# A change to a kernel

A Trainium2 kernel in Tile. Each change is traced through the code before it is run; then its result is given, and at the end why.

## The inputs

From the reference program:

~~~python
D_MODEL = 1024
BATCH = 1
SEQ = 1024
DEPTH = 1
PLE_DIM = 256
NSA_HEADS = 8
NSA_GROUPS = 2
NSA_HPG = NSA_HEADS // NSA_GROUPS
HEAD_DIM = 64
CMP_LEN = 32
CMP_STRIDE = 16
CMP_HIDDEN = 256
SEL_LEN = 64
SEL_TOP = 16
WINDOW = 512
Q_BLOCK = 128
FORCE_SCORE = 1e4
CONV_CH = 512
CONV_WIDTH = 31
D_FF = 2816
FFN_CONV_WIDTH = 3
EPS = 1e-6
NEG = -1e30
NSA_Q = NSA_HEADS * HEAD_DIM
NSA_KV = 3 * 2 * NSA_GROUPS * HEAD_DIM
NSA_GATE = 3 * NSA_HEADS
CONV_IN = 2 * CONV_CH
MERGE = 2 * D_MODEL
N_IN = NSA_Q + NSA_KV + NSA_GATE + CONV_IN + MERGE
IN_SPLITS = (NSA_Q, NSA_Q + NSA_KV, NSA_Q + NSA_KV + NSA_GATE, NSA_Q + NSA_KV + NSA_GATE + CONV_IN)
kernel_name = "hybrid_nsa_conformer_convffn_ple"
_drawn_inputs = setup_inputs
def setup_inputs(seed: int = 0) -> dict:
    key = jax.random.key(seed)
    ks = jax.random.split(key, 32)
    f32 = jnp.float32
    def nrm(k, shape, fan_in):
        return jax.random.normal(k, shape, f32) * (fan_in ** -0.5)
    def gain(k, shape):
        return 1.0 + 0.05 * jax.random.normal(k, shape, f32)
    def small(k, shape):
        return 0.02 * jax.random.normal(k, shape, f32)
    L = DEPTH
    return {
        "x": jax.random.normal(ks[0], (BATCH, SEQ, D_MODEL), f32),
        "p": jax.random.normal(ks[1], (DEPTH, BATCH, SEQ, PLE_DIM), f32),
        "g_mix": gain(ks[2], (L, D_MODEL)),
        "w_in": nrm(ks[3], (L, D_MODEL, N_IN), D_MODEL),
        "cmp_pos_k": small(ks[4], (L, CMP_LEN, HEAD_DIM)),
        "cmp_pos_v": small(ks[5], (L, CMP_LEN, HEAD_DIM)),
        "w_cmp_k1": nrm(ks[6], (L, CMP_LEN * HEAD_DIM, CMP_HIDDEN), CMP_LEN * HEAD_DIM),
        "w_cmp_k2": nrm(ks[7], (L, CMP_HIDDEN, HEAD_DIM), CMP_HIDDEN),
        "w_cmp_v1": nrm(ks[8], (L, CMP_LEN * HEAD_DIM, CMP_HIDDEN), CMP_LEN * HEAD_DIM),
        "w_cmp_v2": nrm(ks[9], (L, CMP_HIDDEN, HEAD_DIM), CMP_HIDDEN),
        "w_o_nsa": nrm(ks[10], (L, NSA_Q, D_MODEL), NSA_Q),
        "conv_w": nrm(ks[11], (L, CONV_WIDTH, CONV_CH), CONV_WIDTH),
        "conv_b": small(ks[12], (L, CONV_CH)),
        "conv_ln_g": gain(ks[13], (L, CONV_CH)),
        "conv_ln_b": small(ks[14], (L, CONV_CH)),
        "w_conv_out": nrm(ks[15], (L, CONV_CH, D_MODEL), CONV_CH),
        "b_conv_out": small(ks[16], (L, D_MODEL)),
        "w_out": nrm(ks[17], (L, D_MODEL, D_MODEL), D_MODEL),
        "g_ffn": gain(ks[18], (L, D_MODEL)),
        "w_up": nrm(ks[19], (L, D_MODEL, 2 * D_FF), D_MODEL),
        "ffn_conv_w": nrm(ks[20], (L, FFN_CONV_WIDTH, 2 * D_FF), FFN_CONV_WIDTH),
        "ffn_conv_b": small(ks[21], (L, 2 * D_FF)),
        "w_down": nrm(ks[22], (L, D_FF, D_MODEL), D_FF),
        "g_ple": gain(ks[23], (L, D_MODEL)),
        "w_ple_gate": nrm(ks[24], (L, D_MODEL, D_MODEL), D_MODEL),
        "w_ple": nrm(ks[25], (L, PLE_DIM, D_MODEL), PLE_DIM),
        "g_final": gain(ks[26], (D_MODEL,)),
    }
def setup_inputs(seed=0):
    import zlib
    import numpy as np
    out = dict(_drawn_inputs(seed))
    spreads = {}
    factors = {'g_mix': 2.765,
     'cmp_pos_k': 23.535,
     'cmp_pos_v': 23.793,
     'conv_b': 4.653,
     'conv_ln_g': 2.965,
     'conv_ln_b': 8.0,
     'b_conv_out': 5.347,
     'ffn_conv_b': 3.941,
     'g_ple': 28.101}
    for name, (base, spread) in spreads.items():
        noise = np.random.default_rng([zlib.crc32(name.encode()), seed]).standard_normal(out[name].shape)
        drawn = base * np.exp(spread * noise) if base else spread * noise
        out[name] = __import__('jax').numpy.asarray(drawn.astype(out[name].dtype))
    for name, factor in factors.items():
        out[name] = (out[name] * factor).astype(out[name].dtype)
    return out
~~~

## The kernel

This version passes the check below. Parts that the changes do not touch are left out, as marked.

~~~python
from contextlib import ExitStack
import numpy as np
import concourse.bass as bass
import concourse.tile as tile
from concourse import mybir
from concourse._compat import with_exitstack
from concourse.masks import make_identity
F32 = mybir.dt.float32
F32R = mybir.dt.float32r
AF = mybir.ActivationFunctionType
ALU = mybir.AluOpType
AX = mybir.AxisListType
T = 1024
D = 1024
NF = 22
NEG = -1e30
EPS = 1e-6
C_CW = 0
C_CB = C_CW + 4 * 31
C_BO = C_CB + 4
C_FW = C_BO + 8
C_FB = C_FW + 44 * 3
C_PK = C_FB + 44
C_PV = C_PK + 16
C_GM = C_PV + 16
C_N = C_GM + 8
@with_exitstack
def tile_hybrid_block(ctx: ExitStack, tc: tile.TileContext, a: dict, out: bass.AP):
    nc = tc.nc
    PS = bass.MemoryType.PSUM
    const = ctx.enter_context(tc.tile_pool(name="const", bufs=1))
    small = ctx.enter_context(tc.tile_pool(name="small", bufs=4))
    wp = ctx.enter_context(tc.tile_pool(name="wp", bufs=2))
    dp = ctx.enter_context(tc.tile_pool(name="dp", bufs=1, space=bass.MemoryType.DRAM))
    cnt = [0]
    def nm(s):
        cnt[0] += 1
        return f"{s}{cnt[0]}"
    def pin(ins):
        return tc.keep_in_program_order(ins)
    class Pool:
        def __init__(self, name, bufs, **kw):
            self.stack = ExitStack()
            self.pool = self.stack.enter_context(tc.tile_pool(name=name, bufs=bufs, reuse_waits="tile", **kw))
        def __call__(self, shape, tag, dt=F32, **kw):
            return self.pool.tile(shape, dt, tag=tag, name=nm(tag), **kw)
        def close(self):
            self.stack.close()
    def weave(*lists):
        items = []
        for li, (l, lo, hi) in enumerate(lists):
            for j, f in enumerate(l):
                items.append((lo + (hi - lo) * (j + 0.5) / len(l), li, f))
        for _, _, f in sorted(items, key=lambda x: x[:2]):
            f()
    cv = const.tile([128, C_N], F32, name="cv")
    ident = const.tile([128, 128], F32, name="ident")
    make_identity(nc, ident)
    nhalf = const.tile([128, 32], F32, name="nhalf")[:, 0:1]
    nc.gpsimd.memset(nhalf, -0.5)
    order, pools = [], {"wp": wp}
    raws, made, raw_of, pair_of = [], [], {}, {}
    ahead = [2]
    lo_eng = [nc.vector]
    def w_fetch():
        while order and len(raws) < ahead[0]:
            key, src, n, pl, th, tl = order.pop(0)
            raw = wp.tile([128, n], F32, tag="wr", bufs=3, name=nm("wr"))
            nc.sync.dma_start(raw if len(src.shape) == 2 else raw.rearrange("p (c n) -> p c n", c=src.shape[1]), src)
            raws.append((key, raw, n, pl, th, tl))
    def w_split(after=None, before=None):
        w_fetch()
        if raws and raws[0][3] in pools:
            key, raw, n, pl, th, tl = raws.pop(0)
            hi = pools[pl].tile([128, n], F32R, tag=th, name=nm("wh"))
            lo = pools[pl].tile([128, n], F32R, tag=tl, name=nm("wl"))
            if before is not None:
                nc.gpsimd.tensor_copy(hi[:, 0:1], before)
            nc.scalar.activation(hi, raw, AF.Copy)
            if after is not None:
                nc.gpsimd.tensor_copy(lo.rearrange("p (c n) -> p c n", n=512)[:, :, 0], after.to_broadcast([128, n // 512]))
            for c0 in range(0, n, 512):
                cs = slice(c0, min(c0 + 512, n))
                lo_eng[0].tensor_tensor(lo[:, cs], raw[:, cs], hi[:, cs], op=ALU.subtract)
            raw_of[key] = raw
            made.append((key, (hi, lo)))
    def w_get(key):
        while not made:
            assert order or raws, key
            w_split()
        k, w = made.pop(0)
        assert k == key, (k, key)
        return w
    def add_w(key, src, n, pl="wp", th="wh", tl="wl"):
        order.append((key, src, n, pl, th, tl))
    def w_half(name, c):
        if c % 2 == 0:
            pair_of[name] = w_get((name, c // 2))
        return tuple(w[:, 512 * (c % 2):512 * (c % 2) + 512] for w in pair_of[name])
    def add_z(c):
        add_w(("z", c), a["w_z"][c], 1024)
    NDENSE, NFILL = 8, 6
    gate_chunks = list(range(16, 32))
# ... lines 104 to 108 left out
    for j, (k0, nk) in enumerate(((0, 3), (3, 3), (6, 2))):
        add_w(("v", j), a["w_v"][:, 280 * k0:280 * (k0 + nk)], 280 * nk, "qo", "q", "q")
    for c in [0, 1] + gate_chunks[NDENSE:NDENSE + NFILL] + [2, 3] + gate_chunks[NDENSE + NFILL:]:
        add_z(c)
    EARLY, NE = (3,), 4
    def add_pairs(name, src):
        for c in range(0, 8, 2):
            add_w((name, c // 2), src[c:c + 2].rearrange("c p n -> p c n"), 1024)
    add_pairs("co", a["w_co"])
    add_pairs("o", a["w_o"])
    def add_pw(js, *pool):
        held = None
        for j in js:
            if held != j // 2:
                add_w(("p", j // 2), a["p_t"][j // 2], 1024, *pool)
                held = j // 2
            add_w(("pl", j), a["w_pl"][j % 2], 1024, *pool)
    LATE = [j for j in range(4) if j not in EARLY]
    add_pw(LATE, "pp", "p", "p")
    add_w(("up", 0), a["w_up"][0], 1024, "wu")
    add_pw(EARLY)
    for j in range(1, NF):
        add_w(("up", j), a["w_up"][j], 1024)
    def split_psum(hi, lo, ps):
        nc.scalar.activation(hi, ps, AF.Copy)
        nc.vector.tensor_sub(lo, ps, hi)
    def mm(o, l, r, s, e):
        nc.tensor.matmul(o, l, r, start=s, stop=e, skip_group_check=True)
    def mm3(outs, wh, wl, movs, first, last):
        for j, (mh, ml) in enumerate(movs):
            mm(outs[j], wh, mh, first, False)
            mm(outs[j], wh, ml, False, False)
        for j, (mh, ml) in enumerate(movs):
            mm(outs[j], wl, mh, False, last)
    def rms_a(xt, gb, un):
        ss = small.tile([128, 1], F32, tag="ss", name=nm("ss"))
        nc.scalar.activation(un, xt, AF.Square, accum_out=ss)
        ms = small.tile([128, 1], F32, tag="ms", name=nm("ms"))
        nc.vector.tensor_scalar(ms, ss, 1.0 / D, EPS, op0=ALU.mult, op1=ALU.add)
        rs = small.tile([128, 1], F32, tag="rs", name=nm("rs"))
        nc.gpsimd.tensor_tensor(rs, ms, nhalf, op=ALU.pow)
        nc.vector.scalar_tensor_tensor(un, xt, rs, gb, op0=ALU.mult, op1=ALU.mult)
    psum = [Pool("ps1", 8, space=PS)]
    def tt_():
        return psum[0]([128, 512], "t")
    def tr4(src):
        pt = tt_().rearrange("p (k t) -> p k t", k=4)
        for k in range(4):
            nc.tensor.transpose(pt[:, k], src[:, 128 * k:128 * k + 128], ident)
        return pt
    def tr_split(src, dst, i):
        c0 = (i % 4) * 128
        pt = tr4(src)
        for kk in range(2):
            hi, lo = dst[kk]
            split_psum(hi[:, :, c0:c0 + 128], lo[:, :, c0:c0 + 128], pt[:, 2 * kk:2 * kk + 2])
    def bcast_row(pl, tag, idx, **kw):
        g = pl([128, D], tag, **kw)
        nc.scalar.dma_start(g, a["gains"][idx:idx + 1, :].partition_broadcast(128))
        return g
    def half_tiles(pl, tag, n):
        return [(pl([128, 2, 512], tag, F32R), pl([128, 2, 512], tag, F32R)) for _ in range(n)]
    gt_d = dp.tile([16, 128, T], F32, name="gt_d")
    bp_d = dp.tile([8, 128, T], F32, name="bp_d")
    pw_d = dp.tile([8, 128, D], F32, name="pw_d")
    kv_d = dp.tile([6, 128, T], F32, name="kv_d")
    y_d = dp.tile([8, 128, 512], F32, name="y_d")
    h_d = dp.tile([8, 128, D], F32, name="h_d")
    a_d = dp.tile([8, NF // 2, 128, 512], F32, name="a_d")
    o_d = dp.tile([4, 128, T], F32, name="o_d")
    ac = Pool("ac", 1, side="right")
    cw2 = ac([128, 172], "cw2")[:, 0:124]
    qo = Pool("qo", 6, side="right")
    pools["qo"] = qo.pool
    up_ = Pool("up", 16, side="right")
    kv = Pool("kv", 2)
    l2 = Pool("l2", 13)
    def s2(shape, dt=F32):
        return l2(shape, "s", dt)
# ... lines 188 to 190 left out
    def a_load(i):
        xs[i] = s2([128, D])
        nc.sync.dma_start(xs[i], a["x"][i * 128:(i + 1) * 128, :])
    def a_norm(i):
        ss = small.tile([128, 1], F32, tag="ss", name=nm("ss"))
        nc.scalar.activation(sq, xs[i], AF.Square, accum_out=ss)
        ms = small.tile([128, 1], F32, tag="ms", name=nm("ms"))
        nc.vector.tensor_scalar(ms, ss, 1.0 / D, EPS, op0=ALU.mult, op1=ALU.add)
        rs = small.tile([128, 1], F32, tag="rs", name=nm("rs"))
        nc.gpsimd.tensor_tensor(rs, ms, nhalf, op=ALU.pow)
        for n in range(2 if i < 4 else 1):
            cs = slice(512 * n, 512 * n + 512) if i < 4 else slice(0, D)
            nc.vector.tensor_scalar(xs[i][:, cs], xs[i][:, cs], rs, None, op0=ALU.mult)
        return rs
    def a_tr(i, pt, k):
        c0 = 128 * (i % 4)
        nc.tensor.transpose(pt[:, c0:c0 + 128], xs[i][:, 128 * k:128 * k + 128], ident)
    def a_out(th, pt, k):
        hi, lo = u[th][k // 2]
        g = cv[:, C_GM + k:C_GM + k + 1]
        nc.scalar.activation(hi[:, k % 2], pt, AF.Copy, scale=g)
        nc.vector.scalar_tensor_tensor(lo[:, k % 2], pt, g, hi[:, k % 2], op0=ALU.mult, op1=ALU.subtract)
    def zsteps(z, w, th, nk=8, src=None, split=1):
        wh, wl = w
        srcs = src or u
        def step(k):
            sl = slice(128 * k, 128 * k + 128)
            movs = []
            for h in th:
                hi, lo = srcs[h][k // 2]
                movs.append((hi[:, k % 2], lo[:, k % 2]))
            mm3([z[h] for h in th], wh[:, sl], wl[:, sl], movs, k == 0, k == nk - 1)
            if k == split:
                w_split()
# ... lines 225 to 227 left out
    def drain(n):
        for _ in range(n):
            if bg:
                bg.pop(0)()
    def run(steps, rate=0.0):
        for f in steps:
            f()
            owed[0] += rate
            drain(int(owed[0]))
            owed[0] -= int(owed[0])
    def zchunk(c):
        w = w_get(("z", c))
        z = [tt_(), tt_()]
        return z, zsteps(z, w, (0, 1))
    HS = [slice(0, 512), slice(512, 1024)]
    acc = []
    TAPS = 0.9
    def glu_gate(zg):
        tg = s2([128, T])
        for h in range(2):
            nc.scalar.activation(tg[:, HS[h]], zg[h], AF.Tanh, scale=0.5)
        return tg
# ... lines 250 to 258 left out
        def tap(s):
            nc.vector.scalar_tensor_tensor(ac[:, s:], c[:, :T - s], cw2[:, w0 + 30 - s:w0 + 31 - s],
                                           ac[:, s:], op0=ALU.mult, op1=ALU.add)
# ... lines 262 to 285 left out
    def a_late(k):
        pts.append(tt_())
        for i in range(4):
            a_tr(i, pts[k], k)
# ... lines 290 to 294 left out
    def a2_tr(i, k):
        if k not in pt2:
            pt2[k] = tt_()
        a_tr(i, pt2[k], k)
# ... lines 299 to 303 left out
        aa.append(lambda i=i: rs8.update({i: a_norm(i)}))
# ... lines 305 to 316 left out
    ahead[0] = 3
# ... lines 318 to 344 left out
    def cmp_w(which):
        cmp["w", which] = [s2([128, 4, 256]) for _ in range(4)]
        for q4 in range(4):
            nc.sync.dma_start(cmp["w", which][q4], a["w_cmp1"][which, q4])
    def cmp_h(which):
# ... lines 350 to 360 left out
        hb = small.tile([128, 2], F32, tag="hb", name=nm("hb"))
        hid = s2([128, 4, 2, 126])
        x1, x2, th = hid[:, 0], hid[:, 1], hid[:, 2]
# ... lines 364 to 368 left out
        nc.scalar.activation(th, x2, AF.Tanh, scale=0.7978845608028654)
        nc.vector.scalar_tensor_tensor(x1, th, 1.0, x1, op0=ALU.add, op1=ALU.mult)
# ... lines 371 to 394 left out
    def cmp_z(which):
        z, st = zchunk(4 + which)
        run(st, TAPS)
        cmp_w(which)
        cmp_e(which, z)
    cmp_z(0)
    def gate_end(c, z, t):
        for h in range(2):
            nc.scalar.activation(t[:, HS[h]], z[h], AF.Tanh, scale=0.5)
        nc.scalar.dma_start(gt_d[c - 16], t)
    side = {1: [lambda: cmp_h(0)], 3: [lambda: cmp_h(1), lambda: cmp_o(0)], 5: [lambda: cmp_o(1)]}
# ... lines 406 to 409 left out
        weave(([lambda f=f: run([f], TAPS) for f in st], 0, 1), (side.get(j, []), 0, 1))
# ... lines 411 to 414 left out
    def ln_a(i):
# ... lines 416 to 419 left out
        st = small.tile([128, 6], F32, tag="st", name=nm("st"))
        nc.vector.bn_stats(st, pt)
        mv = small.tile([128, 2], F32, tag="mv", name=nm("mv"))
        nc.vector.bn_aggr(mv, st)
        ms = small.tile([128, 1], F32, tag="ms", name=nm("ms"))
        nc.vector.tensor_scalar(ms, mv[:, 1:2], EPS, None, op0=ALU.add)
        rs = small.tile([128, 1], F32, tag="rs", name=nm("rs"))
# ... lines 427 to 435 left out
    KS, KW, V = {}, {}, {}
# ... lines 437 to 442 left out
    for br in range(2):
# ... lines 444 to 447 left out
        for th in range(2):
            for g in range(2):
                src = z[th][64 * g:64 * g + 64]
                off = 64 if br == 0 and g == 0 else 0
                KK = KS[g] if br == 0 else KW[g]
# ... lines 453 to 461 left out
        hi, lo = w_get(("v", j))
# ... lines 463 to 469 left out
        th, t0 = divmod(i, 4)
# ... lines 471 to 485 left out
    weave(([lambda i=i: v_tile(i) for i in range(8)], 0, 1), ([lambda i=i: ln_a(i) for i in range(6)], 0, 1))
# ... lines 487 to 489 left out
    Q = [[None] * 4 for _ in range(2)]
    def q_end(c, z):
        for th in range(2):
            q = qo([128, 2, 512], "q", F32R)
            Q[th][c] = q
            for hh in range(2):
                src = z[th][64 * hh:64 * hh + 64]
                nc.scalar.activation(q[0:64, hh], src, AF.Copy)
                nc.scalar.activation(q[64:128, hh], src, AF.Copy)
                nc.vector.tensor_sub(q[64:128, hh], src, q[64:128, hh])
    z, st = zchunk(0)
    weave((st, 0, 1), ([lambda i=i: ln_a(i) for i in (6, 7)], 0, 1))
# ... lines 502 to 521 left out
    at = Pool("at", 6)
    O = [[None] * 4 for _ in range(2)]
    obank, cbank = {}, {}
    LAG = 3
    pend = []
    def later(f):
        pend.append(f)
        while len(pend) > LAG:
            pend.pop(0)()
    def segments(n):
        m = -(-n // 512)
        res, s = [], 0
        for j in range(m):
            e = n if j == m - 1 else (n * (j + 1) // m) // 2 * 2
            res.append((s, e))
            s = e
        return res
# ... lines 539 to 552 left out
    def qk_steps(un):
        i, g = un.i, un.g
        KK = KS[g] if un.br == 1 else KW[g]
        th, t0 = i // 4, 128 * (i % 4)
        def step(h, si):
            if h == 0 and si == 0:
                un.mx = as_([128, 2, 8], "mx")
                if un.br == 1:
                    un.S = at([128, 2, T], "S1", bufs=2)
                    if un.hp == 0:
                        cbank[i] = (at([128, 4, 64], "cs", bufs=2), as_([128, 4], "cmx"))
                else:
                    un.S = at([128, 2, 640], "S2", bufs=2)
            S = un.S[:, h]
            q = Q[th][2 * g + un.hp][:, h, t0:t0 + 128]
            s, e = un.segs[si]
            ps = tt_()
            mm(ps[:, 0:e - s], q, KK[0][:, un.k0 + s:un.k0 + e], True, False)
            mm(ps[:, 0:e - s], q, KK[1][:, un.k0 + s:un.k0 + e], False, True)
            o = 0
            if un.nc and si == 0:
                o = un.nc
                C, cmx = cbank[i]
                hd = 2 * un.hp + h
                nc.vector.tensor_tensor_reduce(out=C[:, hd], in0=ps[:, 0:64], in1=cm[:, i], scale=0.125,
                                               scalar=-3e38, op0=ALU.add, op1=ALU.max,
                                               accum_out=cmx[:, hd:hd + 1])
            n = e - s - o
            d = slice(s + o - un.nc, e - un.nc)
            mxo = un.mx[:, h, si:si + 1]
            mask = None
            if si == un.nseg - 1:
                mask = dm[:, 512 - n:512]
            elif un.br == 2 and i >= 4 and si == 0:
                mask = em[:, 0:n]
            if mask is not None:
                nc.vector.tensor_tensor_reduce(out=S[:, d], in0=ps[:, o:e - s], in1=mask, scale=0.125,
                                               scalar=-3e38, op0=ALU.add, op1=ALU.max, accum_out=mxo)
            else:
                nc.vector.tensor_scalar(S[:, d], ps[:, o:e - s], 0.125, -3e38, op0=ALU.mult, op1=ALU.max,
                                        accum_out=mxo)
        return [(lambda h=h, si=si: step(h, si)) for h in range(2) for si in range(un.nseg)]
    NAHEAD = 2
    def norm(un, b):
        d = un.S[:, :, 256 * b:min(256 * b + 256, 128 * un.nb)]
        nc.gpsimd.tensor_tensor(d, d, un.r.unsqueeze(2).to_broadcast([128, 2, d.shape[2]]), op=ALU.mult)
# ... lines 599 to 602 left out
        def s_max():
            un.ngm = as_([128, 2], "ngm")
            nc.vector.tensor_reduce(un.ngm, un.mx[:, :, 0:un.nseg], axis=AX.X, op=ALU.max, negate=True)
            un.sm = as_([128, 2], "sm")
            un.r = as_([128, 2], "r")
        def s_exp(h):
            nc.scalar.activation(un.S[:, h, 0:nk], un.S[:, h, 0:nk], AF.Exp, bias=un.ngm[:, h:h + 1],
                                 accum_out=un.sm[:, h:h + 1])
        def s_r():
            nc.vector.reciprocal(un.r, un.sm)
            nc.vector.tensor_mul(un.r, un.r, gts[:, i, gi:gi + 2])
        def c_sub():
            C, cmx = cbank[i]
            nc.gpsimd.tensor_tensor(C, C, cmx.unsqueeze(2).to_broadcast([128, 4, 64]), op=ALU.subtract)
            nc.scalar.activation(C, C, AF.Exp)
        def c_norm():
            C, cmx = cbank[i]
            csm, rc = as_([128, 4], "csm"), as_([128, 4], "rc")
            nc.vector.tensor_reduce(csm, C, axis=AX.X, op=ALU.add)
            nc.vector.reciprocal(rc, csm)
            nc.vector.tensor_mul(rc, rc, gts[:, i, g * 4:g * 4 + 4])
            nc.gpsimd.tensor_tensor(C, C, rc.unsqueeze(2).to_broadcast([128, 4, 64]), op=ALU.mult)
# ... lines 625 to 630 left out
    def av_steps(un):
# ... lines 632 to 635 left out
        def bstep(b):
# ... lines 637 to 645 left out
            P = at([128, 2, 512], "P", F32R, bufs=4)
            split_psum(P[:, 0, 0:n], P[:, 1, 0:n], pt[:, 0:n])
            def f():
                if i not in obank:
                    obank[i] = tt_()
                    first = True
                else:
                    first = False
                ob = obank[i][:, 256 * hp:256 * hp + 256]
                for x, blk in enumerate(blks):
                    sb = un.k0 // 128 + blk
                    v = V[g][sb // 4][:, sb % 4, un.br - 1]
                    end = last and b == npair - 1 and x == len(blks) - 1
                    mm(ob, v, P[:, 0, 256 * x:256 * x + 256], first and x == 0, False)
                    mm(ob, v, P[:, 1, 256 * x:256 * x + 256], False, end)
                if last and b == npair - 1:
                    fin(i, g)
            later(f)
        def cstep():
            C, _ = cbank.pop(i)
# ... lines 666 to 669 left out
            P = at([128, 2, 512], "P", F32R, bufs=4)
            split_psum(P[:, 0, 0:256], P[:, 1, 0:256], pt[:, 0:256])
            def f():
                ob = obank[i].rearrange("p (a b t) -> p a b t", a=2, b=2)
                for par in range(2):
                    mm(ob[:, :, par], vcz[:, par, g], P[:, 0, 0:256], False, False)
                    mm(ob[:, :, par], vcz[:, par, g], P[:, 1, 0:256], False, False)
# ... lines 677 to 684 left out
        th, t0 = i // 4, 128 * (i % 4)
        lo = at([128, 2, 128], "olo", bufs=1)
# ... lines 687 to 699 left out
    WA, WB, WC = 0.5, 3, 0.1
    QK, SM = 3, 2
# ... lines 702 to 730 left out
        def step(k, half):
            if k == 0 and half == 0:
                st["w"] = w_get(("z", c))
                st["z"] = [tt_(), tt_()]
            z, (wh, wl) = st["z"], st["w"]
            sl = slice(128 * k, 128 * k + 128)
            for h in range(2):
                hi, lo = u[h][k // 2]
                if half == 0:
                    mm(z[h], wh[:, sl], hi[:, k % 2], k == 0, False)
                    mm(z[h], wh[:, sl], lo[:, k % 2], False, False)
                else:
                    mm(z[h], wl[:, sl], hi[:, k % 2], False, k == 7)
            if half == 1 and k == 1:
                w_split()
            if half == 1 and k == 7:
                end(c, z)
        return [((0.85, 0.43)[half], lambda k=k, half=half: step(k, half)) for k in range(8) for half in range(2)]
    def gate_fill(c):
        return chunk_fill(c, lambda c, z: gate_end(c, z, at([128, T], "t", bufs=3)))
    def kv_back(g):
        KS[g] = [kv([128, 1088], "ks", F32R) for _ in range(2)]
        KW[g] = [kv([128, T], "kw", F32R) for _ in range(2)]
        for p in range(2):
            nc.gpsimd.tensor_copy(KS[g][p][:, 0:64], kcs[:, g, p])
            nc.gpsimd.dma_start(KS[g][p][:, 64:1088], kv_d[p])
            nc.gpsimd.dma_start(KW[g][p], kv_d[2 + p])
# ... lines 758 to 774 left out
    def swap():
        up_.close()
        hold["o0"] = Pool("o0", 4, side="right")
        hold["cx"] = Pool("cx", 12, side="right")
        for q in (2, 3):
            ln_b0(q, hold["cx"]([128, 2, 512], "p"))
    def o_back():
        for th in range(2):
            for pr in range(2):
                O[th][pr] = hold["o0"]([128, 2, 512], "o", F32R)
                nc.gpsimd.dma_start(O[th][pr].rearrange("p a t -> p (a t)"), o_d[2 * th + pr])
    def ln_b0(q, t=None):
        t = t or at([128, 2, 512], "t", bufs=3)
        for r in range(2):
            hold["y", 2 * q + r] = t[:, r]
            nc.sync.dma_start(t[:, r], y_d[2 * q + r])
    def ln_b1(i):
        if i % 4 == 0:
            c2[i // 4] = half_tiles(hold["cx"], "p", 2)
        tr_split(hold.pop(("y", i)), c2[i // 4], i)
        if i == 5:
            w_split()
    def yb_fill(c):
        st = {}
        def step(k):
            if k == 0:
                st["t"] = at([128, T], "t", bufs=3)
                nc.sync.dma_start(st["t"], gt_d[8 + c])
                w = w_half("co", c)
                st["z"] = [tt_(), tt_()]
                st["s"] = zsteps(st["z"], w, (0, 1), nk=4, src=c2, split=0 if c % 2 == 0 else -1)
            st["s"].pop(0)()
            if k == 3:
                t, ys = st["t"], at([128, T], "t", bufs=3)
                for h in range(2):
                    nc.scalar.activation(ys[:, HS[h]], st["z"][h], AF.Identity, bias=cv[:, C_BO + c:C_BO + c + 1],
                                         scale=0.5)
                    nc.vector.scalar_tensor_tensor(t[:, HS[h]], t[:, HS[h]], 1.0, ys[:, HS[h]],
                                                   op0=ALU.add, op1=ALU.mult)
                nc.sync.dma_start(bp_d[c], t)
        return [(1.3, lambda k=k: step(k)) for k in range(4)]
    def pw_steps(j, tag):
        th, n = divmod(j, 2)
        def step(i):
            if i == 0:
                if hold.get("pk") != (th, tag):
                    hold["pk"] = (th, tag)
                    hold["p"] = w_get(("p", th))
                hold["w"] = w_get(("pl", j))
                w_split()
            (ph, pl), (wh, wl) = hold["p"], hold["w"]
            ps = tt_()
            for k in range(2):
                hs = slice(512 * k + 128 * i, 512 * k + 128 * i + 128)
                mm(ps, ph[:, hs], wh[:, HS[k]], k == 0, False)
                mm(ps, ph[:, hs], wl[:, HS[k]], False, False)
                mm(ps, pl[:, hs], wh[:, HS[k]], False, k == 1)
            o = f2()
            nc.scalar.activation(o, ps, AF.Copy)
            nc.sync.dma_start(pw_d[4 * th + i, :, HS[n]], o)
        return [lambda i=i: step(i) for i in range(4)]
    fill1 = [f for c in gate_chunks[NDENSE + NFILL:] for f in gate_fill(c)]
    pre = [f for _, f in fill1[:18]]
    fill1 = fill1[18:]
    fill1.insert(-8, (0.1, lambda: ln_b0(0)))
    fill1.insert(-3, (0.1, lambda: ln_b0(1)))
    fill1 += [(0.1, swap)] + [(0.45, lambda i=i: ln_b1(i)) for i in range(8)] + [(0.1, o_back)]
    for c in range(8):
        fill1 += yb_fill(c)
    attention(1, pre, fill1)
    while pend:
        pend.pop(0)()
    at.close()
    as_.close()
    kv.close()
    lo_eng[0] = nc.vector
    mp = Pool("mp", 8)
    mw = Pool("mw", 8)
    me = Pool("me", 6)
    mq = []
    M, W, t2o, s1o, s2o, ops_o, pair_o = [None] * 8, [[None] * 4 for _ in range(2)], {}, {}, {}, {}, []
    SEQO = [(op, k) for op in (1, 2, 6, 5, 3, 7, 4) for k in range(4)]
    def s_(k):
        return me([128, 512], "e") if k < 3 else mq[0]([128, 512], "e", bufs=2)
    def x_(m):
        if m >= 26:
            return [me([128, 512], "e", F32R) for _ in range(2)]
        pl, n = (me, 4) if m % 3 < 2 else (mq[0], 3)
        return [pl([128, 512], "x", F32R, bufs=n) for _ in range(2)]
    def w_tile(tag, dt=F32R):
        t = wp.tile([128, 1024], dt, tag=tag, name=nm(tag))
        return t[:, HS[0]], t[:, HS[1]]
    def o_load(q):
        n, k = divmod(q, 4)
        W[n][k] = mw([128, 1024], "w")
        nc.sync.dma_start(W[n][k], a["w_ot"][n, k])
    def blocks(k):
        (a11, a21), (a12, a22) = ([M[2 * k + j][:, HS[h]] for h in range(2)] for j in range(2))
        (b11, b21), (b12, b22) = ([None if W[n][k] is None else W[n][k][:, HS[h]] for h in range(2)] for n in range(2))
        return a11, a21, a12, a22, b11, b21, b12, b22
    def o_s(k):
        a11, a21, _, a22 = blocks(k)[:4]
        s1o[k], s2o[k] = s_(k), s_(k)
        nc.vector.tensor_tensor(s1o[k], a21, a22, op=ALU.add)
        nc.vector.tensor_tensor(s2o[k], s1o[k], a11, op=ALU.subtract)
    def o_t(k):
        b11, _, b12, b22 = blocks(k)[4:]
        t2o[k] = mq[0]([128, 512], "t2", bufs=4)
        nc.vector.tensor_tensor(b11, b12, b11, op=ALU.subtract)
        nc.vector.tensor_tensor(t2o[k], b22, b11, op=ALU.subtract)
        nc.vector.tensor_tensor(b12, b22, b12, op=ALU.subtract)
    def o_prep(m):
# ... lines 887 to 890 left out
        V = nc.vector
        if op == 3:
            V.tensor_tensor(s2o[k], a12, s2o[k], op=ALU.subtract)
        elif op == 7:
            V.tensor_tensor(a21, a11, a21, op=ALU.subtract)
        elif op == 4:
            V.tensor_tensor(b21, b21, t2o[k], op=ALU.subtract)
        x, b = {1: (a11, b11), 2: (a12, b21), 6: (s2o.get(k), t2o.get(k)), 5: (s1o.get(k), b11), 3: (s2o.get(k), b22),
                7: (a21, b12), 4: (a22, b21)}[op]
        if op == 4:
            b2 = mp([128, T], "m", F32R)
            pair_o.append((b2[:, HS[0]], b2[:, HS[1]]))
        elif m % 2 == 0:
            pair_o.extend(zip(w_tile("wh"), w_tile("wl")))
        bh, bl = pair_o.pop(0)
        ah, al = x_(m)
# ... lines 907 to 911 left out
    def ya_steps(z, w, th, split=0):
        wh, wl = w
        def step(k):
            sl = slice(128 * k, 128 * k + 128)
            mm3([z[h] for h in th], wh[:, sl], wl[:, sl], [(O[h][k][:, 0], O[h][k][:, 1]) for h in th],
                k == 0, k == 3)
            if k == split:
                w_split()
        return [(lambda k=k: step(k)) for k in range(4)]
    cx = hold["cx"]
    for c in range(8):
# ... lines 923 to 928 left out
        for th in range(2):
# ... lines 930 to 932 left out
        if c in (3, 5, 7):
            o_s((c - 3) // 2)
    cx.close()
    mq.append(Pool("mq", 9))
    hold["o0"].close()
    qo.close()
    ac.close()
    pad = Pool("pad", 1, side="right")
    nc.gpsimd.memset(pad([128, 248], "pad")[:, 0:1], 0.0)
    fp = Pool("fp", 10, side="right")
    pp = Pool("pp", 4, side="right")
    pools["pp"] = pp.pool
    def f4():
        return fp([128, T], "f")
    def f2():
        return fp([128, 512], "s", bufs=5)
    H = [None] * 8
    gffn = f4()
    nc.scalar.dma_start(gffn, a["gains"][1:2, :].partition_broadcast(128))
    ob = {}
    def o_mm(ms, i):
        for m in ms:
            op, k = SEQO[m]
            name, first, r, n = SUMS[op]
            if op in (1, 2) and k == 0:
                ob[name, i] = tt_()
            z = ob[name, i]
            ah, al, bh, bl = ops_o[m]
            ts_ = slice(128 * i, 128 * i + 128)
            mm(z, ah[:, ts_], bh, first and k == 0, False)
            mm(z, ah[:, ts_], bl, False, False)
            mm(z, al[:, ts_], bh, False, k == 3)
            if k == 3:
                hh = H[4 * r + i][:, HS[n]]
                nc.vector.scalar_tensor_tensor(hh, z, 0.5, hh, op0=ALU.mult, op1=ALU.add)
    SUMS = {1: ("A", True, 0, 0), 2: ("E", True, 0, 0), 6: ("A", False, 0, 1), 5: ("E", True, 1, 1),
            3: ("E", False, 0, 1), 7: ("A", False, 1, 1), 4: ("A", False, 1, 0)}
    def pair(pl):
        return pl([128, 4, 512], "T", F32R), pl([128, 4, 512], "T", F32R)
    TO = {}
    nun = {}
    def norm_a(i):
        nun[i] = f4()
        rms_a(H[i], gffn, nun[i])
        nc.sync.dma_start(h_d[i], H[i])
    def put(op, i, src):
        c0 = 128 * (i % 4)
        hi, lo = TO[op]
        hi, lo = hi[:, :, c0:c0 + 128], lo[:, :, c0:c0 + 128]
        src = src.rearrange("p (k t) -> p k t", k=4) if len(src.shape) == 2 else src
        nc.scalar.activation(hi, src, AF.Copy)
        nc.vector.tensor_tensor(lo, src, hi, op=ALU.subtract)
    def put_dma(op, i, src):
        c0 = 128 * (i % 4)
        hi, lo = TO[op]
        hi, lo = hi[:, :, c0:c0 + 128], lo[:, :, c0:c0 + 128]
        nc.scalar.activation(hi, src, AF.Copy)
        nc.scalar.activation(lo, hi, AF.Copy, scale=-1.0)
        nc.gpsimd.dma_start(lo, src, accum_op=ALU.add)
    def norm_b(i, b):
        put(1 + b, i, tr4(nun[i][:, HS[b]]))
    def norm_c(i):
        c0 = 128 * (i % 4)
        cs = slice(c0, c0 + 128)
        p1 = tt_().rearrange("p (k t) -> p k t", k=4)
        for k in range(4):
            nc.tensor.matmul(p1[:, k], nun[i][:, 128 * k:128 * k + 128], ident, start=k == 0, stop=k == 3,
                             is_transpose=True, skip_group_check=True)
        p2 = tr4(nun[i][:, HS[1]])
        def f3():
            return gA([128, 4, 128], "S", bufs=10)
        t3 = f3()
        nc.scalar.activation(t3, p1, AF.Copy)
        for part in TO[1]:
            mm(p1, nid, part[:, :, cs], False, part is TO[1][1])
        t1 = f3()
        nc.scalar.activation(t1, p1, AF.Copy)
        put(5, i, p1)
        t2 = f3()
        nc.vector.tensor_tensor(t2, p2, t1, op=ALU.subtract)
        put(6, i, t2)
        nc.vector.tensor_tensor(t3, p2, t3, op=ALU.subtract)
        put(7, i, t3)
        put(3, i, p2)
        p4 = tt_().rearrange("p (k t) -> p k t", k=4)
        for part in TO[2]:
            mm(p4, pid, part[:, :, cs], part is TO[2][0], part is TO[2][1])
        t4 = f3()
        nc.vector.tensor_tensor(t4, p4, t2, op=ALU.subtract)
        put_dma(4, i, t4)
    def o_steps(lo, hi):
        def step(m):
            op, k = SEQO[m]
            o_prep(m + 2)
            if m < 4 or 8 <= m < 12:
                i = m if m < 4 else m - 4
                H[i] = f4()
                nc.scalar.activation(H[i][:, 0:1], ops_o[m][0].bitcast(F32)[:, 0:1], AF.Copy)
                nc.gpsimd.dma_start(H[i], a["x"][128 * i:128 * i + 128, :])
            if 3 <= m < 7:
                o_t(m - 3)
            if op == 4:
                if k == 0:
                    pools["wu"] = wp
                if k == 2:
                    w_split()
                if k == 3:
                    for i in range(4):
                        o_mm([m - 3, m - 2, m - 1, m], i)
                        if i < 3:
                            norm_a(4 + i)
            elif k == 3:
                for i in range(4):
                    o_mm([m - 1, m], i)
            elif k < 2:
                for i in range(4):
                    o_mm([m], i)
        return [lambda m=m: step(m) for m in range(lo, hi)]
    for m in range(2):
        o_prep(m)
    o_s(3)
    weave((o_steps(0, 20), 0, 1), ([f for j in LATE for f in pw_steps(j, 0)], 0, 0.7))
    pp.close()
    gA4 = Pool("gA4", 4, side="right")
    for op in (1, 2):
        TO[op] = pair(gA4)
    weave((o_steps(20, 28), 0, 1),
          ([f for i in range(4) for f in (lambda i=i: norm_a(i), lambda i=i: norm_b(i, 0), lambda i=i: norm_b(i, 1))],
           0, 0.8))
    mq[0].close()
    me.close()
    mw.close()
    mp.close()
    gB = Pool("gB", 10)
    gA = Pool("gA", 1)
    pn = gA([128, 512], "pn", F32R)
    pid, nid = pn[:, 0:128], pn[:, 128:256]
    nc.scalar.activation(pid, ident, AF.Copy)
    nc.scalar.activation(nid, ident, AF.Copy, scale=-1.0)
    for op in (6, 5, 7, 3, 4):
        TO[op] = pair(gB)
    ORDER = (1, 2, 6, 5, 7, 3, 4)
    WS, vraw, graw, sums = {}, {}, {}, {}
    zg, zv, bank = {}, {}, {}
    def v_load(j):
        if j < NE:
            graw[j] = f4()
            nc.sync.dma_start(graw[j], a["w_up"][j])
        vraw[j] = f4()
        nc.sync.dma_start(vraw[j], a["w_up"][NF + j])
    def gen(j, op):
        if op == 1:
            WS[j, 0] = w_get(("up", j))
        if op <= 2:
            WS[j, op] = tuple(w[:, HS[op - 1]] for w in WS[j, 0])
            return
        g, v = graw.get(j, raw_of["up", j]), vraw[j]
        a11, a12, a21, a22 = g[:, HS[0]], g[:, HS[1]], v[:, HS[0]], v[:, HS[1]]
        if op == 4:
            src = a22
        else:
            src = f2() if op != 5 else None
            if op == 6:
                s1 = f2()
                sums[j] = (s1, src)
                nc.vector.tensor_tensor(s1, a21, a22, op=ALU.add)
                nc.vector.tensor_tensor(src, s1, a11, op=ALU.subtract)
            elif op == 5:
                src = sums[j][0]
            elif op == 7:
                nc.vector.tensor_tensor(src, a11, a21, op=ALU.subtract)
            elif op == 3:
                nc.vector.tensor_tensor(src, a12, sums[j][1], op=ALU.subtract)
        hi, lo = gA([128, 512], "S", F32R, bufs=10), gA([128, 512], "S", F32R, bufs=10)
        nc.scalar.activation(hi, src, AF.Copy)
        nc.vector.tensor_tensor(lo, src, hi, op=ALU.subtract)
        WS[j, op] = (hi, lo)
    def prod(j, op):
        nb, first, last = {1: ("A", True, True), 2: ("B", True, True), 6: ("A", False, True), 5: ("E", True, True),
                           7: ("A", False, True), 3: ("E", False, True), 4: ("A", False, True)}[op]
        if first:
            bank[j, nb] = tt_()
        z = bank[j, nb]
        wh, wl = WS.pop((j, op))
        th, tl = TO[op]
        for k in range(4):
            sl = slice(128 * k, 128 * k + 128)
            mm(z, wh[:, sl], th[:, k], first and k == 0, False)
            mm(z, wh[:, sl], tl[:, k], False, False)
            mm(z, wl[:, sl], th[:, k], False, k == 3)
        if op == 1:
            zg[j] = f4()
        if op == 5:
            zv[j] = f4()
        d = (zg if op in (1, 2, 6, 3) else zv)[j][:, HS[op not in (1, 2, 4)]]
        if op in (1, 6, 5, 4):
            nc.scalar.activation(d, z, AF.Copy)
        else:
            nc.vector.tensor_add(d, z, d)
        if op == 4:
            conv_g(j)
        if op == 5:
            conv_v(j - 1)
    def conv_g(j):
        o = conv3(j, zg[j])
        nc.scalar.activation(o, o, AF.Gelu_apprx_tanh)
        zg[j] = o
    def conv_v(j):
        if j >= 0:
            o = conv3(NF + j, zv[j])
            (nc.gpsimd if j < NF - 1 else nc.vector).tensor_tensor(o, zg[j], o, op=ALU.mult)
            spill(j, o, nc.scalar if j < NF - 1 else nc.gpsimd)
# ... lines 1145 to 1162 left out
    def conv3(c, z):
        o = f4()
        wc = C_FW + 3 * c
        nc.scalar.activation(o, z, AF.Identity, bias=cv[:, C_FB + c:C_FB + c + 1], scale=cv[:, wc + 2:wc + 3])
        nc.vector.scalar_tensor_tensor(o[:, 1:], z[:, :T - 1], cv[:, wc + 1:wc + 2], o[:, 1:],
                                       op0=ALU.mult, op1=ALU.add)
        nc.vector.scalar_tensor_tensor(o[:, 2:], z[:, :T - 2], cv[:, wc:wc + 1], o[:, 2:],
                                       op0=ALU.mult, op1=ALU.add)
        return o
    PG = {m: q for q, m in enumerate([*range(30, 45, 2), *range(54, 69, 2)])}
    vp = []
    NK = NF // 2
    SEQ = [(op, k) for op in (1, 2, 6, 5, 3, 7, 4) for k in range(NK)]
    raw_a, raw_b, raw_c, ops_a, ops_b, t1, t2, t3 = ({} for _ in range(8))
    pair_b, wg, wgr = [], {}, {}
    def v_():
        return vp[0]([128, 512], "v")
    def load(src):
        r = gd([128, 512], "r", bufs=10)
        nc.sync.dma_start(r, src)
        return r
    def a_tile():
        return gd([128, 512], "a", F32R)
    def d_load(m):
        if m >= len(SEQ):
            return
        op, k = SEQ[m]
        raw_a[m] = load(a_d[op, k])
        be, bo = a["w_dn"][2 * k], a["w_dn"][2 * k + 1]
        if op == 1:
            raw_b[m] = load(be[:, HS[0]])
        elif op == 2:
            raw_b[m] = load(bo[:, HS[0]])
            raw_c[m] = load(be[:, HS[1]])
        elif op == 6:
            raw_b[m] = load(bo[:, HS[1]])
        elif op == 3:
            raw_b[m] = load(bo[:, HS[1]])
        elif op == 4:
            raw_b[m] = load(bo[:, HS[0]])
    def h_load(m):
# ... lines 1204 to 1218 left out
    def d_keep(m):
        k = SEQ[m][1]
        t1[k] = v_()
        nc.scalar.activation(t1[k], raw_c.pop(m), AF.Copy)
    def d_prep(m):
# ... lines 1224 to 1226 left out
        if m % 2 == 0:
            pair_b.extend(zip(w_tile("wh"), w_tile("wl")))
        hi, lo = pair_b.pop(0)
        if op == 5:
            b = t1.pop(k)
        elif op == 7:
            b = t3.pop(k)
        else:
            b = raw_b.pop(m)
        if op == 2:
            c, t3[k] = raw_c.pop(m), v_()
            nc.vector.tensor_sub(t1[k], c, t1[k])
            nc.scalar.activation(t3[k], c, AF.Copy)
        elif op == 6:
            t2[k] = v_()
            nc.vector.tensor_sub(t2[k], b, t1[k])
            b = t2[k]
        elif op == 3:
            nc.vector.tensor_sub(t3[k], b, t3[k])
        elif op == 4:
            nc.vector.tensor_sub(b, b, t2.pop(k))
        nc.scalar.activation(hi, b, AF.Copy)
        nc.vector.tensor_tensor(lo, b, hi, op=ALU.subtract)
        ops_b[m] = (hi, lo)
        x = raw_a.pop(m)
        hi, lo = a_tile(), a_tile()
# ... lines 1253 to 1258 left out
                d_keep(m)
        if m - 1 in PG:
            q = PG[m - 1]
            r = wgr.pop(q)
            hi, lo = vp[0]([128, 512], "v", F32R), vp[0]([128, 512], "v", F32R)
            pin(nc.scalar.activation(hi, r, AF.Copy))
            pin(nc.vector.tensor_tensor(lo, r, hi, op=ALU.subtract))
            wg[q] = (hi, lo)
    bk = {}
    early = [[lambda j=j: (gen(j, 1), gen(j, 2), prod(j, 1)), lambda j=j: prod(j, 2)] for j in range(NE)]
    early.insert(1, [f for j in EARLY for f in pw_steps(j, 1)])
    early = [f for l in early for f in l]
    prep = [f for i in range(4, 8) for f in (lambda i=i: i == 7 and norm_a(i), lambda i=i: norm_c(i))]
    prep.insert(7, lambda: v_load(0))
    prep.insert(8, lambda: gen(0, 6))
    weave((early, 0, 1), (prep, 0, 0.5))
    for op in ORDER[3:]:
        gen(0, op)
    for j in range(NF):
        if j + 1 < NF:
            v_load(j + 1)
        for op in ORDER:
            more = j + 1 < NF and (op > 2 or j + 1 >= NE)
            if op > 2 or j >= NE:
                prod(j, op)
            if j == NF - 1 and op == 2:
                gA4.close()
                gd = Pool("gd", 8, side="right")
                for m in range(6):
                    d_load(m)
                for m in range(4):
                    d_prep(m)
            if more:
                gen(j + 1, op)
    gA.close()
    gB.close()
    def d_mm(ms, i):
        for m in ms:
# ... lines 1297 to 1310 left out
    def n_a(i):
        nun[i] = wp.tile([128, D], F32, tag="wr", bufs=3, name=nm("un"))
        rms_a(H[i], gple, nun[i])
    def n_b(i):
        un = nun.pop(i)
        nn[i] = [vp[0]([128, 4, 128], "v", F32R) for _ in range(4)]
        for b in range(2):
            split_psum(nn[i][b], nn[i][2 + b], tr4(un[:, HS[b]]))
    vp.append(Pool("vp", 50))
    for m in range(4):
        d_keep(m)
    gple = gfin = None
    for m, (op, k) in enumerate(SEQ):
        if m > 0:
# ... lines 1325 to 1333 left out
        if k < NK - 2:
            for i in range(4):
                d_mm([m], i)
        elif k == NK - 1:
            for i in range(4):
                d_mm([m - 1, m], i)
                if op == 4 and i < 3:
                    n_b(i) if i < 2 else None
                    n_a(i + 2) if i < 2 else None
        if op == 7 and k in (2, 6):
            n_a(k // 4)
    def gate_out(i):
        nq = nn.pop(i)
        pw = [gd([128, 512], "r", bufs=10) for _ in range(2)]
        for n in range(2):
            nc.sync.dma_start(pw[n], pw_d[i, :, HS[n]])
# ... lines 1350 to 1353 left out
        ss = small.tile([128, 3], F32, tag="ss2", name=nm("ss"))
        fo = wp.tile([128, D], F32, tag="wh", name=nm("fo"))
        steps = []
        def prod(j, k):
            c0, c1 = pieces[j]
            zj = z[j][:, 0:c1 - c0]
            nh, nl = nq[k // 4][:, k % 4], nq[2 + k // 4][:, k % 4]
            wh, wl = (w[:, c0 % 512:(c1 - 1) % 512 + 1] for w in wg[8 * (c0 // 512) + k])
            mm(zj, nh, wh, k == 0, False)
            mm(zj, nh, wl, False, False)
            mm(zj, nl, wh, False, k == 7)
        def post(j):
# ... lines 1366 to 1377 left out
        def end():
            m = len(pieces) - 1
            ms = small.tile([128, 1], F32, tag="ms", name=nm("ms"))
# ... lines 1381 to 1385 left out
            rs = small.tile([128, 1], F32, tag="rs", name=nm("rs"))
# ... lines 1387 to 1416 left out
    def kc(w):
        k, c = w.shape
        return w.reshape(k // 128, 128, c).transpose(1, 0, 2).reshape(128, -1)
# ... lines 1420 to 1437 left out
    def col(v):
        return v.reshape(-1, 128).T
# ... lines 1440 to 1449 left out
def kernel(**inputs):
# ... lines 1451 to 1455 left out
    for name, arr in arrays.items():
        feed[f"in_{name}_dram"] = arr
        aps[name] = nc.dram_tensor(f"in_{name}_dram", arr.shape, mybir.dt.from_np(arr.dtype),
                                   kind="ExternalInput").ap()
    o = nc.dram_tensor("out_0_dram", (T, D), F32, kind="ExternalOutput").ap()
# ... lines 1461 to 1465 left out
~~~

## The check

Each version is built for the chip and then run in the instruction-level simulator with its race detector on. The run must end, and the outputs must be finite and agree with the reference within bounds. A version can fail by a data race, a semaphore race, a deadlock, NaN or inf, wrong values, a read of memory that it has not written, or a refusal by the build. The simulator fills memory that was never written with NaN and refuses most reads of bytes that still belong to an earlier tile. Tile gives a tile its slot at its first write; tiles of one tag take their slots in the order in which the code first writes them, while other ready work may be reordered; a deadlock over slots is found when the kernel is built.

## Change 1, to the kernel above

~~~diff
--- before.py
+++ after.py
@@ -65,15 +65,16 @@
     def w_fetch():
         while order and len(raws) < ahead[0]:
             key, src, n, pl, th, tl = order.pop(0)
-            raw = wp.tile([128, n], F32, tag="wr", bufs=3, name=nm("wr"))
+            raw = wp.tile([128, n], F32 if tl else F32R, tag="wr", bufs=3, name=nm("wr"))
+            src = src if tl else src.bitcast(F32R)
             nc.sync.dma_start(raw if len(src.shape) == 2 else raw.rearrange("p (c n) -> p c n", c=src.shape[1]), src)
-            raws.append((key, raw, n, pl, th, tl))
+            raws.append((key, raw.bitcast(F32), n, pl, th, tl or raw))
     def w_split(after=None, before=None):
         w_fetch()
         if raws and raws[0][3] in pools:
             key, raw, n, pl, th, tl = raws.pop(0)
             hi = pools[pl].tile([128, n], F32R, tag=th, name=nm("wh"))
-            lo = pools[pl].tile([128, n], F32R, tag=tl, name=nm("wl"))
+            lo = pools[pl].tile([128, n], F32R, tag=tl, name=nm("wl")) if isinstance(tl, str) else tl
             if before is not None:
                 nc.gpsimd.tensor_copy(hi[:, 0:1], before)
             nc.scalar.activation(hi, raw, AF.Copy)
@@ -116,17 +117,17 @@
             add_w((name, c // 2), src[c:c + 2].rearrange("c p n -> p c n"), 1024)
     add_pairs("co", a["w_co"])
     add_pairs("o", a["w_o"])
-    def add_pw(js, *pool):
+    def add_pw(js, p_pool, w_pool):
         held = None
         for j in js:
             if held != j // 2:
-                add_w(("p", j // 2), a["p_t"][j // 2], 1024, *pool)
+                add_w(("p", j // 2), a["p_t"][j // 2], 1024, *p_pool)
                 held = j // 2
-            add_w(("pl", j), a["w_pl"][j % 2], 1024, *pool)
+            add_w(("pl", j), a["w_pl"][j % 2], 1024, *w_pool)
     LATE = [j for j in range(4) if j not in EARLY]
-    add_pw(LATE, "pp", "p", "p")
+    add_pw(LATE, ("pp", "p", "p"), ("pp", "p", "p"))
     add_w(("up", 0), a["w_up"][0], 1024, "wu")
-    add_pw(EARLY)
+    add_pw(EARLY, (), ("gx", "x", None))
     for j in range(1, NF):
         add_w(("up", j), a["w_up"][j], 1024)
     def split_psum(hi, lo, ps):
@@ -940,6 +941,7 @@
     pad = Pool("pad", 1, side="right")
     nc.gpsimd.memset(pad([128, 248], "pad")[:, 0:1], 0.0)
     fp = Pool("fp", 10, side="right")
+    gx = Pool("gx", 1, side="right")
     pp = Pool("pp", 4, side="right")
     pools["pp"] = pp.pool
     def f4():
@@ -991,6 +993,8 @@
         nc.gpsimd.dma_start(lo, src, accum_op=ALU.add)
     def norm_b(i, b):
         put(1 + b, i, tr4(nun[i][:, HS[b]]))
+    def f3():
+        return gA([128, 4, 128], "S", bufs=10)
     def norm_c(i):
         c0 = 128 * (i % 4)
         cs = slice(c0, c0 + 128)
@@ -999,10 +1003,9 @@
             nc.tensor.matmul(p1[:, k], nun[i][:, 128 * k:128 * k + 128], ident, start=k == 0, stop=k == 3,
                              is_transpose=True, skip_group_check=True)
         p2 = tr4(nun[i][:, HS[1]])
-        def f3():
-            return gA([128, 4, 128], "S", bufs=10)
         t3 = f3()
         nc.scalar.activation(t3, p1, AF.Copy)
+        yield
         for part in TO[1]:
             mm(p1, nid, part[:, :, cs], False, part is TO[1][1])
         t1 = f3()
@@ -1014,12 +1017,14 @@
         nc.vector.tensor_tensor(t3, p2, t3, op=ALU.subtract)
         put(7, i, t3)
         put(3, i, p2)
+        yield
         p4 = tt_().rearrange("p (k t) -> p k t", k=4)
         for part in TO[2]:
             mm(p4, pid, part[:, :, cs], part is TO[2][0], part is TO[2][1])
         t4 = f3()
         nc.vector.tensor_tensor(t4, p4, t2, op=ALU.subtract)
         put_dma(4, i, t4)
+        yield
     def o_steps(lo, hi):
         def step(m):
             op, k = SEQO[m]
@@ -1034,13 +1039,13 @@
             if op == 4:
                 if k == 0:
                     pools["wu"] = wp
+                    pools["gx"] = gx.pool
                 if k == 2:
                     w_split()
                 if k == 3:
                     for i in range(4):
                         o_mm([m - 3, m - 2, m - 1, m], i)
-                        if i < 3:
-                            norm_a(4 + i)
+                        norm_a(4 + i)
             elif k == 3:
                 for i in range(4):
                     o_mm([m - 1, m], i)
@@ -1107,7 +1112,7 @@
         nc.scalar.activation(hi, src, AF.Copy)
         nc.vector.tensor_tensor(lo, src, hi, op=ALU.subtract)
         WS[j, op] = (hi, lo)
-    def prod(j, op):
+    def prod(j, op, gap=None):
         nb, first, last = {1: ("A", True, True), 2: ("B", True, True), 6: ("A", False, True), 5: ("E", True, True),
                            7: ("A", False, True), 3: ("E", False, True), 4: ("A", False, True)}[op]
         if first:
@@ -1116,6 +1121,8 @@
         wh, wl = WS.pop((j, op))
         th, tl = TO[op]
         for k in range(4):
+            if k == 2 and gap is not None:
+                gap()
             sl = slice(128 * k, 128 * k + 128)
             mm(z, wh[:, sl], th[:, k], first and k == 0, False)
             mm(z, wh[:, sl], tl[:, k], False, False)
@@ -1265,13 +1272,32 @@
             pin(nc.vector.tensor_tensor(lo, r, hi, op=ALU.subtract))
             wg[q] = (hi, lo)
     bk = {}
-    early = [[lambda j=j: (gen(j, 1), gen(j, 2), prod(j, 1)), lambda j=j: prod(j, 2)] for j in range(NE)]
-    early.insert(1, [f for j in EARLY for f in pw_steps(j, 1)])
-    early = [f for l in early for f in l]
-    prep = [f for i in range(4, 8) for f in (lambda i=i: i == 7 and norm_a(i), lambda i=i: norm_c(i))]
-    prep.insert(7, lambda: v_load(0))
-    prep.insert(8, lambda: gen(0, 6))
-    weave((early, 0, 1), (prep, 0, 0.5))
+    def early(at):
+        count = [0]
+        tiles = {i: norm_c(i) for i in range(4, 8)}
+        def between():
+            for i in at.get(count[0], ()):
+                if i == 0:
+                    v_load(0)
+                elif i == 1:
+                    gen(0, 6)
+                else:
+                    next(tiles[i])
+            count[0] += 1
+        between()
+        for j in range(NE):
+            gen(j, 1)
+            gen(j, 2)
+            for op in (1, 2):
+                prod(j, op, between)
+                between()
+            if j == 0:
+                for l in EARLY:
+                    for f in pw_steps(l, 1):
+                        f()
+                        between()
+        return count[0]
+    early({0: [4], 1: [4], 2: [4, 5], 3: [5], 4: [5], 5: [0], 6: [6], 7: [6], 8: [6], 10: [7], 11: [7], 12: [7, 1]})
     for op in ORDER[3:]:
         gen(0, op)
     for j in range(NF):
@@ -1283,6 +1309,7 @@
                 prod(j, op)
             if j == NF - 1 and op == 2:
                 gA4.close()
+                gx.close()
                 gd = Pool("gd", 8, side="right")
                 for m in range(6):
                     d_load(m)
~~~

### Trace

1. The diff in order.
   - `w_fetch`: raw tile (tag "wr", 3 slots, [128, n]) becomes F32R when `tl` is None; source bitcast to F32R; raw is kept as an F32 view, and the tile itself stands in for `tl`.
   - `w_split`: `lo` is either a new tile or the raw tile itself.
   - `add_pw`: separate destinations for "p" and "pl" weights; early ("pl", 3) goes to pool "gx", tag "x", `tl` None.
   - New pool `gx`, one slot of 1024 F32R, on the right side between `fp` and `pp`.
   - `f3` moves out; `norm_c` becomes a generator with three yields.
   - `o_steps`: `pools["gx"]` is set; `norm_a(7)` moves up.
   - `prod` gains `gap`, called at k == 2.
   - `early(at)` replaces the weave; `gx.close()` follows `gA4.close()`.

2. `add_pw` by hand. `EARLY` is (3,) and `LATE` is [0, 1, 2]. LATE adds p0, pl0, pl1, p1, pl2, all with "pp", "p", "p". Then up0 with "wu". Then EARLY adds ("p", 1) with the defaults and ("pl", 3) with "gx", "x", None. Exactly one weight takes the new path, and `add_w` passes None as `tl` unchanged. `w_get` checks keys in order, and the key order is the old one.

3. In-place split of pl3. `nc.scalar.activation(hi, raw, AF.Copy)` reads the F32 view, then `lo_eng[0].tensor_tensor(lo[:, cs], raw[:, cs], hi[:, cs], op=ALU.subtract)` writes the same bytes it reads, over 0..512 and 512..1024. Each output element sits exactly on its input, so no shifted overlap arises, and Tile tracks the activation's read ahead of the write. Is the old raw value needed later? `raw_of["pl", 3]` is set, but the printed reader is `raw_of["up", j]` only. Numerically this closes.

4. The load that fills that tile. For pl3 the line `nc.sync.dma_start(raw if len(src.shape) == 2 else ..., src)` has a destination of dtype F32R in SBUF and a source bitcast to F32R in DRAM. Is an F32R destination legal on the SP queue? The Trainium skill's DMA page states that a float32r source is read as float32, so a float32r destination always counts as a cast. It ties casts during a DMA to the GpSimd software path, and says that this split is enforced at build time. The source bitcast therefore does not help: the source reads as float32 and the destination is still float32r. A `raw.bitcast(F32)` view is made only for the later reader, after the DMA line has used `raw` itself.

5. Comparison with the other printed loads. Transfers into F32R tiles, `nc.gpsimd.dma_start(KS[g][p][:, 64:1088], kv_d[p])`, `nc.gpsimd.dma_start(KW[g][p], kv_d[2 + p])`, the one into `O[th][pr]` and the one in `put_dma`, all go through gpsimd. The printed sync loads go into F32 tiles. So no printed line shows a sync DMA to F32R being accepted. Step 4 is a refusal by the build, at the point where `w_fetch` pops ("pl", 3).

6. Is that point reached? `ahead[0]` is 3. Once pl2 and its predecessors are split into "pp", the fetch loop brings in up0, p1 and pl3. `early` later demands ("pl", 3) through `pw_steps(3, 1)`. The line runs on every build.

7. Remaining places: pool nesting. Right side order is pad, fp, gx, pp; `pp.close()`, then gA4 opens. Later gA4 closes, gx closes, gd opens. Last in, first out holds, and pl3's last use is in `early`, long before.

8. Space in the gA4 phase, bytes per partition. Left: wp 3·4480 + 4·4096 = 29824, const 1408 + 512 + 128 = 2048, and mp, mw, me, mq 32768 + 32768 + 20480 + 18432 = 104448; gB and gA later also make 81920 + 22528 = 104448. Right: 992 + 40960 + 10240 + 4096 + 32768 = 89056. The sum is 225376, plus `small`: seven printed tags of 4 slots at 32 bytes, 896, giving 226272. Against 224 KiB = 229376 about 3 KiB remains. The usable 208 KiB the skill gives disagrees with the passing code: its vp phase already takes 102400 + 29824 + 2048 + 896 + 52192 + 36864 = 224224. So the 16 KiB scratch is not fully charged here. The exact limit is not printed, and this sum grows 2048 past that known total, so the space question stays slightly open.

9. The generators. `between` counts 0 at the start, 1 to 4 for j = 0, 5 to 8 after the four `pw_steps`, and 9 to 12 for j = 1. Tile 4 advances at 0, 1, 2; tile 5 at 2, 3, 4; tile 6 at 6, 7, 8; tile 7 at 10, 11, 12. Each has three yields and gets three `next` calls, so no StopIteration occurs and every `norm_c` body completes. `v_load(0)` at 5 precedes `gen(0, 6)` at 12, which finds `graw[0]`, `vraw[0]` and S tiles.

10. PSUM across yields. `p1` holds its transposes with start at k == 0, then accumulates `nid` matmuls after the yield; other tiles have their own bank, so no foreign start clears it. At most p1, p2 of one or two tiles and a product bank are held, under eight. `prod`'s gap leaves z half accumulated in its own bank, and that is also harmless.

11. `norm_a(7)` earlier: gffn, H[4..7] and nun[4..7] make nine "f" tiles of ten. The weave places every `norm_b` of 0..3 at or below 0.77, before the last `o_steps` call at about 0.94, so the older nun readers already stand in the code. No slot cycle shows.

12. Weight slots: up0 and p1 take the two "wh" slots; `w_split` in `pw_steps` then splits up1, reusing up0's slot after `prod(0, 2)`. The pl3 raw slot is freed after the fourth `pw_steps` matmuls, ahead of any use that could block them.

13. Weighing. The reordering, nesting and slots trace clean, with a small doubt on space. The certain fault comes first: a sync DMA whose destination is F32R counts as a cast, which the hardware queue does not do and which the build is stated to enforce. The forecast is a refusal by the build.

Verdict before the run: the build refuses it (chance of passing: 27 in 100).

### Result

The version was refused by the build.

~~~text
ValueError: only gpsimd can initiate dmas that cast (dtypes that differ, or float32r to float32r), but attempted to cast in_=AP(tensor=DRamTensorHandle(name='in_w_pl_dram', shape=VecI64([2, 128, 1024]), dtype=dt.float32r, base_partition=0, manual_sbuf_range=None, manual_base_name=None, donated_from=None), offset=131072, ap=[[1024, 128], [1, 1024]], const_val=None, runtime_checks=(), dep_tracking_offset=None) to out=AP(tensor=Tile(name='wr1576_8128', shape=VecI64([128, 1024]), dtype=dt.float32r, base_partition=0, manual_sbuf_range=None, manual_base_name=None, donated_from=None), offset=0, ap=[[1024, 128], [1, 1024]], const_val=None, runtime_checks=(), dep_tracking_offset=None)
  line 836, in <lambda>: return [lambda i=i: step(i) for i in range(4)]
  line 825, in step: w_split()
  line 73, in w_split: w_fetch()
  line 70, in w_fetch: nc.sync.dma_start(raw if len(src.shape) == 2 else raw.rearrange("p (c n) -> p c n", c=src.shape[1]), src)
~~~

## Trying a fix

Step 4 found this fault: `wr1576_8128` is the float32r raw tile, and `in_w_pl_dram` at offset 131072 = 128 · 1024 is `w_pl[1]`, hence ("pl", 3). `w_fetch` needs a float32 load; `lo` can take an existing `fp` slot instead.

~~~diff
--- before.py
+++ after.py
@@ -66,8 +66,7 @@
         while order and len(raws) < ahead[0]:
             key, src, n, pl, th, tl = order.pop(0)
-            raw = wp.tile([128, n], F32 if tl else F32R, tag="wr", bufs=3, name=nm("wr"))
-            src = src if tl else src.bitcast(F32R)
+            raw = wp.tile([128, n], F32, tag="wr", bufs=3, name=nm("wr"))
             nc.sync.dma_start(raw if len(src.shape) == 2 else raw.rearrange("p (c n) -> p c n", c=src.shape[1]), src)
-            raws.append((key, raw.bitcast(F32), n, pl, th, tl or raw))
+            raws.append((key, raw, n, pl, th, tl))
     def w_split(after=None, before=None):
         w_fetch()
@@ -75,5 +74,5 @@
             key, raw, n, pl, th, tl = raws.pop(0)
             hi = pools[pl].tile([128, n], F32R, tag=th, name=nm("wh"))
-            lo = pools[pl].tile([128, n], F32R, tag=tl, name=nm("wl")) if isinstance(tl, str) else tl
+            lo = pools[pl].tile([128, n], F32R, tag=tl, name=nm("wl")) if tl else fp([128, n], "f", F32R)
             if before is not None:
                 nc.gpsimd.tensor_copy(hi[:, 0:1], before)
~~~

Every weight load is float32 to float32 again, so the sync queue casts nothing. The `lo` of ("pl", 3) becomes one more "f" tile: beside it only `nun[6]`, `nun[7]` and `zg[0]` are still wanted by later code, well under ten slots, and it dies with the four `pw_steps`. No space is added beyond the total of step 8. What remains open is the space limit and faults in the reordered `early` that the refusal hid. Chance of passing: 80 in 100.

The patched version passed the check.

The run confirms that the float32 load is accepted and that the hunks, space total included, pass the check together; no hunk was tested alone, and the patched version was not run on a chip. The patch cures the fault. It gives up one part of the change, the split in place in the raw tile: `lo` is a separate "f" tile. `gx` and the new order stay. No other printed place needs mending.

## Why change 1 failed

The rule is in the message, and the Trainium skill's DMA page agrees: only gpsimd may start a DMA that casts, and float32r to float32r counts as a cast, so equal dtypes do not help. Before the change the raw tile and its DRAM source were both F32, so the load on the sync queue was a plain copy, and F32R first appeared in what `w_split` wrote.

On a chip. The build refuses this version, so no program exists and nothing reaches a chip.

The trace in hindsight. Step 4 decided it: the F32R destination on the sync queue counts as a cast. Steps 5 and 6 supported it.

One number lacks support. Step 8 has "3·4480" for tag "wr"; the widest "wr" tile is 1024 columns, 4096 bytes, so 4480 is too large. With 4096 the totals fall by 1152 bytes, to 225120 and 223072, and the growth of 2048 is unchanged.

Step 10 counts the banks wrongly when it allows for a single product bank. Ops 6, 7 and 4 add into the same `bank[j, "A"]` as op 1, so that bank is held from `prod(j, 1)` to `prod(j, 4)`. At the gap in `prod(1, 2)` the "A" banks of j = 0 and j = 1, the "B" bank of j = 1, and `p1` and `p2` of tile 7 make five, which is still under eight.

The refusal came before the space doubt was tested. The patched version keeps `gx` and adds no pool or slot, and it built, so the space suffices. It also ran the order that steps 9 to 11 trace. The raw slot of step 12 is a different case there: it is free once the split has read it, and the "f" tile is what lasts until the fourth `pw_steps` matmuls.

To carry over. When a change retypes a tile to F32R so that a DMA can fill it directly, check which engine issues that DMA: float32r to float32r counts as a cast, and only gpsimd may start it.
